# A change to a kernel

A Trainium2 kernel in Tile. Each change is traced through the code before it is run; then its result is given, and at the end why.

## The inputs

From the reference program:

~~~python
D_MODEL = 1024
BATCH = 1
SEQ = 256
DEPTH = 2
D_FF = 2816
FFN_RES_SCALE = 0.5
RMS_EPS = 1e-6
PLE_DIM = 256
QBLK = 128
A_HEADS = 8
A_KV_HEADS = 2
A_GROUP = A_HEADS // A_KV_HEADS
A_HEAD_DIM = 64
WINDOW = 128
B_HEADS = 8
B_Q_LORA = 256
B_KV_LORA = 128
B_NOPE_DIM = 64
B_ROPE_DIM = 32
B_V_DIM = 64
ROPE_THETA = 10000.0
C_HEADS = 16
C_HEAD_DIM = 64
FORGET_BIAS_CENTER = 3.0
N_EVEN = (DEPTH + 1) // 2
N_ODD = DEPTH // 2
EVEN_IN_SPLITS = (A_HEADS * A_HEAD_DIM, A_KV_HEADS * A_HEAD_DIM, A_KV_HEADS * A_HEAD_DIM, B_Q_LORA, B_KV_LORA, B_ROPE_DIM)
EVEN_IN_DIM = A_HEADS * A_HEAD_DIM + 2 * A_KV_HEADS * A_HEAD_DIM + B_Q_LORA + B_KV_LORA + B_ROPE_DIM
EVEN_MIX_DIM = A_HEADS * A_HEAD_DIM + B_HEADS * B_V_DIM
ODD_MIX_DIM = C_HEADS * C_HEAD_DIM
ODD_IN_DIM = 3 * ODD_MIX_DIM + C_HEADS
DEPTH_2 = 1
N_MEM = 256
EPS = 1e-6
NEG = -1e30
MOBA_HEADS = 8
MOBA_HD = 64
MOBA_WIDTH = MOBA_HEADS * MOBA_HD
MOBA_BLOCK = 256
MOBA_TOPK = 3
Q_CHUNK = 128
GMLP_GROUPS = 8
def setup_inputs(seed=0):
    out = dict(first_inputs(seed))
    for name, value in second_inputs(seed + 1).items():
        if name != "x":
            out[name + "_2"] = value
    return out
def setup_inputs(seed=0):
    import zlib
    import numpy as np
    out = dict(_drawn_inputs(seed))
    spreads = {}
    factors = {'ple_norm': 2.811,
     'ev_sinks': 3.7,
     'ev_cq_norm': 4.412,
     'ev_ckv_norm': 3.123,
     'norm_mix_g_2': 4.866,
     'gmlp_norm_g_2': 8.0,
     'norm_xa_g_2': 8.0,
     'norm_mem_g_2': 8.0,
     'norm_ffn_g_2': 30.88,
     'final_g_2': 31.968}
    for name, (base, spread) in spreads.items():
        noise = np.random.default_rng([zlib.crc32(name.encode()), seed]).standard_normal(out[name].shape)
        drawn = base * np.exp(spread * noise) if base else spread * noise
        out[name] = __import__('jax').numpy.asarray(drawn.astype(out[name].dtype))
    for name, factor in factors.items():
        out[name] = (out[name] * factor).astype(out[name].dtype)
    return out
~~~

## The kernel

This version passes the check below. Parts that the changes do not touch are left out, as marked.

~~~python
import numpy as np
import concourse.bass as bass
import concourse.tile as tile
from concourse import mybir
F = mybir.dt.float32
R = mybir.dt.float32r
I32 = mybir.dt.int32
U32 = mybir.dt.uint32
I16 = mybir.dt.int16
B16 = mybir.dt.bfloat16
H16 = mybir.dt.float16
AF = mybir.ActivationFunctionType
OP = mybir.AluOpType
AX = mybir.AxisListType
D = 1024
S = 256
FF = 2816
NCH = FF // 256
# ... lines 19 to 40 left out
def size(dt):
    return 2 if dt in (I16, B16, H16) else 4
class Buf:
    __slots__ = ("shape", "dt", "tag", "slot", "space", "real")
    def __init__(self, shape, dt, tag, slot, space):
        self.shape, self.dt, self.tag, self.slot, self.space, self.real = list(shape), dt, tag, slot, space, None
class View:
    __slots__ = ("buf", "ops", "rows", "at", "dtype")
    def __init__(self, buf, ops, rows, at, dtype):
        self.buf, self.ops, self.rows, self.at, self.dtype = buf, ops, rows, at, dtype
    @property
    def shape(self):
        return (self.rows, *self.at.shape)
    def then(self, name, a, k, at, rows=None, dtype=None):
        return View(self.buf, self.ops + ((name, a, k),), rows or self.rows, at, dtype or self.dtype)
    def __getitem__(self, i):
        i = i if isinstance(i, tuple) else (i,)
        return self.then("__getitem__", (i,), {}, self.at[i[1:]], len(range(self.rows)[i[0]]))
    def unsqueeze(self, i):
        return self.then("unsqueeze", (i,), {}, np.expand_dims(self.at, i - 1))
    def to_broadcast(self, shape):
        return self.then("to_broadcast", (list(shape),), {}, np.broadcast_to(self.at, shape[1:]))
    def bitcast(self, dt):
        a, old, new = self.at, size(self.dtype), size(dt)
        if new < old:
            a = np.stack([a, a + new], -1).reshape(*a.shape[:-1], -1)
        elif new > old:
            a = a[..., ::new // old]
        return self.then("bitcast", (dt,), {}, a, dtype=dt)
    def rearrange(self, pattern, **sizes):
        def parse(side):
            out, group = [], None
            for w in side.replace("(", " ( ").replace(")", " ) ").split():
                if w == "(":
                    group = []
                elif w == ")":
                    out, group = out + [group], None
                elif group is None:
                    out.append([w])
                else:
                    group.append(w)
            return out[1:]
        left, right = (parse(s) for s in pattern.split("->"))
        n = dict(sizes)
        for names, d in zip(left, self.at.shape):
            known = int(np.prod([n[x] for x in names if x in n]))
            for x in names:
                n.setdefault(x, d // known)
        flat = [x for g in left for x in g]
        a = self.at.reshape([n[x] for x in flat]).transpose([flat.index(x) for g in right for x in g])
        return self.then("rearrange", (pattern,), sizes, a.reshape([int(np.prod([n[x] for x in g])) for g in right]))
    def parts(self):
        return np.unique(self.at // 256).tolist()
    def get(self):
        x = self.buf.real
        for name, a, k in self.ops:
            x = getattr(x, name)(*a, **k)
        return x
class Dram(View):
    __slots__ = ()
    def then(self, name, a, k, *_):
        return Dram(self.buf, self.ops + ((name, a, k),), 1, self.at, self.dtype)
    def __getitem__(self, i):
        return self.then("__getitem__", (i,), {})
    def rearrange(self, pattern, **sizes):
        return self.then("rearrange", (pattern,), sizes)
class Ins:
    __slots__ = ("eng", "op", "a", "k", "outs", "reads", "group")
    def __init__(self, eng, op, a, k, outs, reads, group):
        self.eng, self.op, self.a, self.k, self.outs, self.reads, self.group = eng, op, a, k, outs, reads, group
    def emit(self, nc):
        real = {k: v.get() if isinstance(v, View) else v for k, v in self.k.items()}
        return getattr(getattr(nc, self.eng), self.op)(*[v.get() if isinstance(v, View) else v for v in self.a], **real)
class Recorder:
    def __init__(self):
        self.ins, self.group, self.count = [], 0, {}
    def __getattr__(self, engine):
        if engine.startswith("__"):
            raise AttributeError(engine)
        return Engine(self, engine)
    def tile(self, shape, dt, tag, bufs, space):
        k = self.count[tag] = self.count.get(tag, -1) + 1
        b = Buf(shape, dt, tag, k % bufs, space)
        if space == "dr":
            return Dram(b, (), 1, np.zeros(1, int), dt)
        at = (np.arange(int(np.prod(shape[1:]))) * size(dt)).reshape(shape[1:])
        return View(b, (), shape[0], at, dt)
class Engine:
    def __init__(self, rec, name):
        self.rec, self.name = rec, name
    def __getattr__(self, method):
        def call(*a, **k):
            outs = [k[x] for x in ("out", "accum_out") if x in k] + ([] if "out" in k else [a[0]])
            reads = [x for x in (*a, *k.values()) if isinstance(x, View) and not any(x is y for y in outs)]
# ... lines 135 to 140 stand in the diff
        self.fn, self.cost, self.blocks, self.deps, self.side = fn, cost, list(blocks), list(deps), side
        self.back = back
        self.piece, self.end = None, 1e9
def cut(x, w):
    return x.rearrange("p (a b) -> p a b", b=w)
def gap(cost):
    return Unit(None, cost)
def close(units):
    out, wait = [], 0.0
    for u in units:
        if u.fn is None:
            wait += u.cost
            continue
        if wait and out:
            u.deps.append((out[-1], wait))
        wait = 0.0
# ... lines 157 to 159 left out
        out.append(u)
    return out
class Body:
    def __init__(self, tc, ap):
        self.tc, self.nc, self.ap = tc, Recorder(), ap
        self.ev, self.od, self.xa, self.m2, self.pe, self.xu = {}, {}, {}, {}, {}, {}
    def sb(self, shape, dt, tag, bufs=1):
        return self.nc.tile(shape, dt, tag, bufs, "sb")
    def slot(self, tag, bufs, n, dt=F):
        return self.sb([128, n], dt, tag, bufs)
    def short(self, dt=F):
        return self.slot("s", 10, 512, dt)
    def ps(self, shape, tag):
        bufs = 2 if tag[0] == "a" else 1
        full = self.nc.tile([128, 512], F, tag, bufs, "ps")
# ... lines 175 to 178 left out
        elif len(shape) == 4:
            v = v.rearrange("p (a b c) -> p a b c", a=shape[1], b=shape[2])
        return v
    def defer(self, fn, wait=0.0):
        self.pending.append((self.end + wait, fn))
# ... lines 184 to 188 left out
    def lin(self, t, key, nk, cols, getx, tag, done, group=None):
# ... lines 190 to 192 left out
        for k0 in range(0, nk, per):
            ks = list(range(k0, min(nk, k0 + per)))
            def fn(wv, ks=ks):
                if ks[0] == 0:
                    st["ps"] = self.ps([128, w], tag)
# ... lines 198 to 200 left out
                if ks[-1] == nk - 1:
                    self.defer(lambda: done(st["ps"]))
            yield Unit(fn, 3 * w * len(ks) / 2380.0, [(key, k, tuple(cols)) for k in ks])
    def lin2(self, t, key, nk, getx, tags, done, last_split=True):
        st = {}
        n = nk - 2 if last_split else nk
        for k in range(n):
            def fn(wv, k=k):
# ... lines 209 to 213 left out
                if k == nk - 1:
                    self.defer(lambda: (done(0, st[0]), done(1, st[1])))
            yield Unit(fn, 1.28, [(key, k, ((0, 512),)), (key, k, ((512, 512),))])
        if not last_split:
            return
        for hf in range(2):
            def fn(wv, hf=hf):
                if nk == 2:
                    st[hf] = self.ps([128, 512], tags[hf])
                for i, k in enumerate((nk - 2, nk - 1)):
                    xh, xl = getx(k)
                    self.mm3(st[hf], xh, xl, wv[i][0], wv[i][1], k == 0, k == nk - 1)
                self.defer(lambda: done(hf, st[hf]))
            yield Unit(fn, 1.28, [(key, nk - 2, ((512 * hf, 512),)), (key, nk - 1, ((512 * hf, 512),))])
    def rsqrt(self, ss, n, out, g=None):
        g = g or self.nc.gpsimd
        w = self.sb([128, 4], F, "rsq", 3)
        g.tensor_scalar(w[:, 0:1], ss, 1.0 / n, EPS, op0=OP.mult, op1=OP.add)
        g.tensor_scalar(w[:, 2:3].bitcast(I32), w[:, 0:1].bitcast(I32), -0.5, float(0x5F3759DF),
                        op0=OP.mult, op1=OP.add)
        g.tensor_scalar(w[:, 1:2], w[:, 0:1], -0.5, None, op0=OP.mult)
        y = w[:, 2:3]
        for i in range(3):
            g.tensor_scalar(w[:, 3:4], y, y, w[:, 1:2], op0=OP.mult, op1=OP.mult)
            z = out if i == 2 else w[:, 2:3]
            g.tensor_scalar(z, w[:, 3:4], 1.5, y, op0=OP.add, op1=OP.mult)
    def rsqrt2(self, ss, ns, out):
# ... lines 241 to 243 left out
        for i in range(2):
            g.tensor_scalar(v[:, i:i + 1], ss[:, i:i + 1], 1.0 / ns[i], EPS, op0=OP.mult, op1=OP.add)
        g.tensor_scalar(out.bitcast(I32), v.bitcast(I32), -0.5, float(0x5F3759DF), op0=OP.mult, op1=OP.add)
        g.tensor_scalar(xh, v, -0.5, None, op0=OP.mult)
        for i in range(3):
            g.tensor_tensor(u, out, out, op=OP.mult)
            g.tensor_tensor(u, u, xh, op=OP.mult)
            g.tensor_scalar(u, u, 1.5, None, op0=OP.add)
            g.tensor_tensor(out, out, u, op=OP.mult)
    def split_T(self, src, n, dh, dl, tag, gain=None, scale=None):
        nc = self.nc
        tp = self.ps([128, n, 128], tag)
        for j in range(n):
            nc.tensor.transpose(tp[:, j, :], src[:, 128 * j:128 * j + 128], self.ident)
        if gain is None:
            if scale is None:
                nc.scalar.activation(dh, tp, AF.Copy)
                nc.vector.tensor_tensor(dl, tp, dh.bitcast(F), op=OP.subtract)
            else:
                nc.scalar.activation(dh, tp, AF.Copy, scale=scale)
                nc.vector.scalar_tensor_tensor(dl, tp, scale, dh.bitcast(F), op0=OP.mult, op1=OP.subtract)
        else:
            for j in range(n):
                nc.scalar.activation(dh[:, j, :], tp[:, j, :], AF.Copy, scale=gain[:, j:j + 1])
            for j in range(n):
                nc.vector.scalar_tensor_tensor(dl[:, j, :], tp[:, j, :], gain[:, j:j + 1],
                                               dh[:, j, :].bitcast(F), op0=OP.mult, op1=OP.subtract)
# ... lines 271 to 275 left out
    def sumsq(self, src, n, ss=None):
        ss = self.sb([128, 1], F, "ss", 4) if ss is None else ss
        self.nc.scalar.activation(self.slot("junk", 1, 512).bitcast(mybir.dt.bfloat16)[:, :n], src, AF.Square,
                                  accum_out=ss)
# ... lines 280 to 283 left out
    def norm(self, t, name, src=None, rname="rs", pre=PRE, post=POST, tags="pa", fn=None, half=False):
        gi = 0 if name == "fin" else GAINS.index(name) * 8
        def part(hf):
            def run(_):
                gains = self.gfin if name == "fin" else self.gcols
                s = self.h[t] if src is None else src(t)
# ... lines 290 to 293 left out
        def stats(_):
            ss = self.sumsq(self.h[t] if src is None else src(t), 1024)
            self.rs[t] = self.sb([128, 1], F, f"{rname}{t}", 2)
            self.rsqrt(ss, 1024, self.rs[t])
            if half:
                self.half_rs(t)
            if fn is not None and t == 0:
                self.prime(fn)
        if name in EARLY:
            yield Unit(part(0), 0.43, back=[(2, SOON[0]), (1, SOON[1])])
            yield Unit(part(1), 0.43, back=[(2, SOON[2])])
        else:
            yield gap(pre)
            yield Unit(part(0), 0.43)
            yield Unit(part(1), 0.43)
        yield Unit(stats, 0.0)
        yield gap(post)
    def ffn(self, t, key, normname):
        nc = self.nc
        yield from self.norm(t, normname, fn=None if key == "ffa0" else AF.Silu)
# ... lines 314 to 316 left out
        def gu(c):
            def done(ps):
                w = self.short()
                sg = w[:, :256]
                nc.scalar.activation(sg, ps[:, :256], AF.Silu, scale=self.rs[t])
                act[c] = w[:, 256:512]
                nc.vector.scalar_tensor_tensor(act[c], ps[:, 256:], self.rs[t], sg, op0=OP.mult, op1=OP.mult)
            return list(self.lin(t, key + "gu", 8, [(256 * c, 256), (FF + 256 * c, 256)], self.getx(t), f"m{t}", done))
# ... lines 325 to 328 left out
        def dn(c):
            last = c == NCH - 1
            for i in range(2):
                def fn(wv, i=i):
# ... lines 333 to 335 left out
                    for j in range(2):
                        k, hf = (j, i) if last else (i, j)
                        self.mm3(acc[hf], h[:, k, :], l[:, k, :], wv[j][0], wv[j][1],
                                 c == 0 and k == 0, last and k == 1)
                    if last:
                        hs = self.h[t][:, 512 * i:512 * i + 512]
                        nc.vector.scalar_tensor_tensor(hs, acc[i], 0.5, hs, op0=OP.mult, op1=OP.add)
                if last:
                    b = [(key + "dn", 2 * c + j, ((512 * i, 512),)) for j in range(2)]
                else:
                    b = [(key + "dn", 2 * c + i, ((512 * j, 512),)) for j in range(2)]
# ... lines 347 to 369 left out
    def ple(self, t, i):
        nc = self.nc
        pp = {}
        def load(_):
# ... lines 374 to 376 left out
            nc.scalar.activation(pp["H"], raw, AF.Copy)
            nc.vector.tensor_tensor(pp["L"], raw, pp["H"].bitcast(F), op=OP.subtract)
# ... lines 379 to 381 left out
        ns = list(self.norm(t, f"ple_norm{i}", tags="mp", half=True))
# ... lines 383 to 386 left out
        def gdone(hf):
            def done(ps):
                th = self.sb([128, 512], F, "rope", 2)
                nc.scalar.activation(th, ps, AF.Tanh, scale=self.hr[t])
                nc.vector.scalar_tensor_tensor(th, th, 1.0, pp[hf], op0=OP.add, op1=OP.mult)
                hs = self.h[t][:, 512 * hf:512 * hf + 512]
                nc.vector.scalar_tensor_tensor(hs, th, 0.5, hs, op0=OP.mult, op1=OP.add)
            return done
        for hf in range(2):
            yield from self.lin(t, f"pleg{i}", 8, [(512 * hf, 512)], self.getx(t), f"{'mp'[hf]}{t}", gdone(hf))
    def attn(self, t, nh, nk, qk, v, hd, out, scale, mask, sink=None, cq=None, tags=("p", "m")):
# ... lines 398 to 403 left out
        def scores(g):
            def fn(_):
# ... lines 406 to 408 left out
                for b in range(0, 4, hb):
                    ps = self.ps([128, hb, K], f"a{t}")
                    for j in range(hb):
                        q, ks = qk(4 * g + b + j)
                        for c, kk in enumerate(ks):
                            nc.tensor.matmul(ps[:, j, 128 * c:128 * c + 128], q, kk, start=True, stop=True)
                    for j in range(b, b + hb):
                        m, o, i = mask(4 * g + j), s[j // hb][:, j % hb, :], ps[:, j - b, :]
                        if m is None:
                            m = self.mask[:, :128].unsqueeze(1).to_broadcast([128, nk, 128])
                            o, i = cut(o, 128), cut(i, 128)
                        nc.vector.tensor_tensor_reduce(
                            out=o, in0=i, in1=m, op0=OP.add, op1=OP.max, scale=scale, scalar=-3e38,
                            accum_out=mx[:, j:j + 1])
                    k = slice(b, b + hb)
                    if sink is not None:
                        nc.vector.tensor_tensor(mx[:, k], mx[:, k], sink(g)[:, k], op=OP.max)
                    if cq is not None:
                        nc.vector.tensor_tensor(sm[:, 3, k], mx[:, k], cq(g)[:, k], op=OP.add)
                        nc.vector.tensor_tensor(neg[:, k], cq(g)[:, k], sm[:, 3, k], op=OP.subtract)
                    else:
                        nc.vector.tensor_scalar(neg[:, k], mx[:, k], -1.0, None, op0=OP.mult)
                if sink is not None:
                    nc.gpsimd.tensor_tensor(sm[:, 3], sink(g), mx, op=OP.subtract)
                st[g] = (s, sm)
            return Unit(fn, 0.86 * nk)
        def exps(g, b):
            def fn(_):
                s, sm = st[g]
                neg, den = sm[:, 1], sm[:, 2]
                for j in range(b, b + hb):
                    e = s[j // hb][:, j % hb, :]
                    nc.scalar.activation(e, e, AF.Exp, bias=neg[:, j:j + 1], accum_out=den[:, j:j + 1])
                if sink is not None and b + hb == 4:
                    nc.scalar.activation(sm[:, 4], sm[:, 3], AF.Exp)
                    nc.gpsimd.tensor_tensor(den, den, sm[:, 4], op=OP.add)
# ... lines 445 to 453 left out
        def trans(g):
            def fn(_):
                s, _ = st[g]
                pT = []
                for i, b in enumerate(range(0, 4, hb)):
                    tp = self.ps([128, hb, nk, 128], f"{tags[i % len(tags)]}{t}")
                    for j in range(hb):
                        for c in range(nk):
                            nc.tensor.transpose(tp[:, j, c, :], s[i][:, j, 128 * c:128 * c + 128], self.ident)
                    p = self.sb([128, 512], F, "pTs", 4).rearrange("p (a b c) -> p a b c", a=hb, b=nk)
# ... lines 464 to 485 left out
        S, W, T, P = ([f(g) for g in range(ng)] for f in (scores, weights, trans, pv))
        E = [[exps(g, b) for b in range(0, 4, hb)] for g in range(ng)]
# ... lines 488 to 511 left out
        sb = cs[:, 1].unsqueeze(1).to_broadcast([128, nh, half])
# ... lines 513 to 517 left out
    def heads_T(self, src, w, n, dst, tag):
        nc = self.nc
        tp = self.ps([128, n, 128], tag)
# ... lines 521 to 523 left out
    def residual(self, t):
        def done(hf, ps):
# ... lines 526 to 528 left out
    def even(self, t):
        nc = self.nc
        yield from self.norm(t, "mix_norm0")
        V = self.ev.setdefault(t, {})
# ... lines 533 to 584 left out
        a = list(self.attn(
            t, 8, t + 1, aqk, lambda h: [self.ev[c]["av"][:, 64 * (h // 4):64 * (h // 4) + 64] for c in range(t + 1)],
            64, self.outT(t), 0.125,
            mask=lambda h: self.alibi[:, h, 128 * (1 - t):], sink=lambda g: self.sinks[:, 4 * g:4 * g + 4],
# ... lines 589 to 621 left out
        _, _, W0, T0, P0, W1, T1, P1 = a
# ... lines 623 to 628 left out
    def sb_later(self, V, key, shape, tag, bufs):
        def get():
            if key not in V:
                V[key] = self.sb(shape, F, tag, bufs)
            return V[key]
        return get
    def odd(self, t):
        nc = self.nc
        yield from self.norm(t, "mix_norm1")
        V = self.od.setdefault(t, {})
# ... lines 639 to 648 left out
        def cat(nm, hf, w):
            def done(ps):
# ... lines 651 to 657 left out
        def vdone(hf):
            def done(ps):
# ... lines 660 to 684 left out
        def outs(c, n):
# ... lines 686 to 704 left out
        kT, qT = ([catT(nm, g) for g in range(4)] for nm in "kq")
# ... lines 706 to 714 left out
    def memkv(self, t):
        nc = self.nc
        V = self.xa.setdefault(t, {})
# ... lines 718 to 728 left out
        def half(hf):
# ... lines 730 to 766 left out
    def mix2(self, t):
        nc = self.nc
        V = self.m2.setdefault(t, {})
# ... lines 770 to 772 left out
        def qk(nm):
            def done(ps):
# ... lines 775 to 794 left out
        def gelu(nm):
            def done(ps):
# ... lines 797 to 807 left out
        def outs(c, n):
# ... lines 809 to 830 left out
        def gate(nm, hf):
            def done(ps):
# ... lines 833 to 848 left out
        order = [a[0], 1, a[1], 1, a[2], 1, a[3], 2, a[4], 1, a[5], 1, a[6], 2, a[7], 3, [Unit(sgu, 0.86)], 3,
# ... lines 850 to 857 left out
        def branch(nm):
            def done(hf, ps):
# ... lines 860 to 886 left out
    def cross(self, t, mk, kT, mv):
        nc = self.nc
        V = self.xa[t]
# ... lines 890 to 901 left out
        def qT(_):
# ... lines 903 to 910 left out
        if t == 1:
            for u in (self.xu[0][0], a[0][0]):
                u.deps.append((kT, 0.6))
            for u in (self.xu[0][1], a[3][0]):
                u.deps.append((mv[-1], 0.8))
# ... lines 916 to 948 left out
    def weights(self, units):
        self.pieces = []
        cur = 0
        for u in units[0]:
# ... lines 953 to 956 left out
            if not self.pieces or cur + w > PIECE:
                self.pieces.append([])
# ... lines 959 to 970 left out
        self.items = []
        for j in range(128 + DAHEAD):
            if j >= DAHEAD:
                self.items.append(("U", j - DAHEAD))
            if j < 128:
                self.items.append(("D", j))
        n = len(self.pieces)
        self.slots = [p % NHL for p in range(n)] + [m % NP for m in range(len(self.items))]
        last = {}
        self.prev = []
        for p, sl in enumerate(self.slots):
            self.prev.append(last.get(sl, -1))
            last[sl] = p
    def pack(self, get):
        out = np.empty(self.offs[-1], np.float32)
        for p, off, n in zip(self.pieces, self.offs, self.widths):
            v = out[off:off + 128 * n].reshape(128, n)
            c = 0
            for key, k, cols in p:
                for c0, w in cols:
                    v[:, c:c + w] = get(key)[128 * k:128 * k + 128, c0:c0 + w]
                    c += w
        return out
    def load_piece(self, p):
# ... lines 995 to 998 left out
        else:
            w = PIECE
            kind, j = self.items[p - n]
            src = self.ap["wdn"][j] if kind == "D" else self.ap["wup"][:, j, :]
        raw = self.sb([128, PIECE], F, "raw", NRAW)[:, :w]
        self.nc.sync.dma_start(raw, src)
        self.raw[p] = raw
    def split(self, p):
        nc = self.nc
        while self.next_load < len(self.slots) and self.next_load < p + NRAW:
# ... lines 1009 to 1013 left out
        nc.scalar.activation(h, src, AF.Copy)
        d = w - self.share
        nc.vector.tensor_tensor(l[:, :d], src[:, :d], h[:, :d].bitcast(F), op=OP.subtract)
        if self.share:
            nc.gpsimd.tensor_tensor(l[:, d:], src[:, d:], h[:, d:].bitcast(F), op=OP.subtract)
        self.hl[p] = (h, l)
    def prefetch(self, upto, oldest):
        while self.next_split < len(self.slots) and self.next_split <= upto and self.prev[self.next_split] < oldest:
            self.split(self.next_split)
            self.next_split += 1
    def run_units(self, units):
        pos = [0, 0]
        pe, split = 0.0, 0.0
        ready = {}
        need = []
        for t in range(2):
            n, last = [0] * (len(units[t]) + 1), len(self.pieces)
            n[-1] = last
            for i in range(len(units[t]) - 1, -1, -1):
                if units[t][i].piece is not None:
                    last = units[t][i].piece[0]
                n[i] = last
            need.append(n)
        def oldest():
            return min(need[0][pos[0]], need[1][pos[1]])
        def prefetch(upto):
# ... lines 1040 to 1042 left out
            for p in range(n, self.next_split):
                split = max(split, pe) + SPLIT[0]
                ready[p] = split + SPLIT[1]
        def start(t):
# ... lines 1047 to 1050 left out
            if u.piece is not None:
# ... lines 1052 to 1054 left out
                r = max(r, ready[p] if p in ready else max(pe, split) + SPLIT[2])
            return r
        self.pending = []
        def flush(now):
            due = sorted((x for x in self.pending if x[0] <= now + 0.01), key=lambda x: x[0])
            self.pending = [x for x in self.pending if x[0] > now + 0.01]
            for x in due:
                x[1]()
        def sides(t):
            while pos[t] < len(units[t]) and units[t][pos[t]].side:
                u = units[t][pos[t]]
                u.end = max(d.end + w for d, w in u.deps)
                self.pending.append((u.end, lambda f=u.fn: f(None)))
                pos[t] += 1
        while pos[0] < len(units[0]) or pos[1] < len(units[1]):
# ... lines 1070 to 1077 left out
            if u.piece is not None:
# ... lines 1079 to 1081 left out
                for b in u.blocks:
                    w = sum(x[1] for x in b[2])
                    wv.append((h[:, c:c + w], l[:, c:c + w]))
# ... lines 1085 to 1095 left out
    def peer_q(self, t):
        nc = self.nc
        V = self.pe.setdefault(t, {})
# ... lines 1099 to 1110 left out
        def qdone(c):
            def done(ps):
                V["q", c] = cut(self.slot("qT", 4, 512), 128)
                nc.scalar.activation(V["q", c], cut(ps, 128), AF.Copy, scale=self.rs[t])
            return done
        def qT(c):
            def fn(_):
                V["qT", c] = cut(self.slot("pTs", 4, 512), 128)
                self.heads_T(V.pop(("q", c)), 128, 4, V["qT", c], f"{'m' if c == 3 else 'p'}{t}")
            return Unit(fn, 0.4)
        def best(c):
            def fn(_):
                if c == 0:
                    w = self.slot("C1", 2, 1040)
# ... lines 1125 to 1129 left out
                q = V.pop(("qT", c))
                for j in range(4):
                    nc.tensor.matmul(ps[:, j, :], q[:, j, :], self.subT[:, 4 * c + j, :], start=True, stop=True)
                nc.scalar.activation(V["s"][:, 4 * c:4 * c + 4], ps, AF.Copy)
# ... lines 1134 to 1136 left out
        for c in range(4):
            us = list(self.lin(t, "peer_q", 8, [(512 * c, 512)], self.getx(t), f"m{t}", qdone(c)))
            yield us[0]
            if c > 0:
                yield qT(c - 1)
# ... lines 1142 to 1152 left out
        yield qT(3)
# ... lines 1154 to 1161 left out
    def top16(self, srcs, n, v, iu):
        nc = self.nc
        mr = cut(self.slot("junk", 1, 512), 128)[:, :, :n]
        for j, x in enumerate(srcs):
            nc.vector.max(v[:, j, :8], x)
        for j, x in enumerate(srcs):
            nc.vector.match_replace(out=mr[:, j], in_to_replace=v[:, j, :8], in_values=x, imm_value=-3e38)
        for j, x in enumerate(srcs):
            nc.vector.max_index(iu[:, j, :8], v[:, j, :8], x)
        for j, x in enumerate(srcs):
            nc.vector.max(v[:, j, 8:], mr[:, j])
        for j, x in enumerate(srcs):
            nc.vector.max_index(iu[:, j, 8:], v[:, j, 8:], mr[:, j])
    def peer_sel(self, t):
        nc = self.nc
        V = self.pe[t]
        def cand(_):
            w = self.slot("C2", 2, 1040)
# ... lines 1180 to 1186 left out
            for a in range(8):
                n = PAIRS[a]
                for eng, d, x in ((nc.vector, V["c"], v), (nc.gpsimd, V["e"], f)):
                    eng.tensor_tensor(d[:, :, o:o + n], x[:, :, 1, :n],
                                      x[:, :, 0, a:a + 1].to_broadcast([128, 8, n]), op=OP.add)
                o += n
            for eng, d, x in ((nc.vector, V["c"], v), (nc.gpsimd, V["e"], f)):
                eng.tensor_tensor(d[:, :, o:], x[:, :, 0, 8:], x[:, :, 1, 0:1].to_broadcast([128, 8, 8]), op=OP.add)
            w = self.slot("V", 2, 1024)
            names = ["tv", "tp", "tf", "ex", "es", "ei", "i1"]
            for i, nm in enumerate(names):
                V[nm] = w[:, 128 * i:128 * i + 128]
            V["sum"], V["rec"] = w[:, 896:904], w[:, 904:912]
        def top(hs):
            def fn(_):
                self.top16([V["c"][:, h, :] for h in hs], NC, cut(V["tv"], 16)[:, hs[0]:hs[-1] + 1],
                           cut(V["tp"], 16).bitcast(U32)[:, hs[0]:hs[-1] + 1])
            return fn
        def exps(_):
            tv, ex = cut(V["tv"], 16), cut(V["ex"], 16)
            nc.vector.tensor_copy(V["tf"], V["tp"].bitcast(U32))
            nc.vector.tensor_tensor(ex, tv, tv[:, :, 0:1].to_broadcast([128, 8, 16]), op=OP.subtract)
            nc.scalar.activation(V["ex"], V["ex"], AF.Exp)
        def soft(_):
            ex = cut(V["ex"], 16)
            nc.vector.reduce_sum(V["sum"], ex, axis=AX.X)
            nc.vector.reciprocal(V["rec"], V["sum"])
            nc.vector.tensor_tensor(ex, ex, V["rec"].unsqueeze(2).to_broadcast([128, 8, 16]), op=OP.mult)
        def dec(h):
            def fn(_):
                eq = cut(self.slot("E", 2, 1024)[:, :16 * NC], NC)
                nc.vector.tensor_tensor(eq, self.iota[:, :NC].unsqueeze(1).to_broadcast([128, 16, NC]),
                                        cut(V["tf"], 16)[:, h, :].unsqueeze(2).to_broadcast([128, 16, NC]),
                                        op=OP.is_equal)
                nc.gpsimd.tensor_tensor(eq, eq, V["e"][:, h, :].unsqueeze(1).to_broadcast([128, 16, NC]), op=OP.mult)
                V["eq", h] = eq
            return fn
        def red(h):
            def fn(_):
                nc.vector.reduce_sum(cut(V["es"], 16)[:, h, :], V.pop(("eq", h)), axis=AX.X)
            return fn
        def fin(_):
            ei, i1 = V["ei"].bitcast(I32), V["i1"].bitcast(I32)
            nc.vector.tensor_copy(ei, V["es"])
            nc.vector.tensor_scalar(i1, ei, 7, None, op0=OP.logical_shift_right)
            nc.vector.tensor_scalar(ei, ei, 127, None, op0=OP.bitwise_and)
# ... lines 1233 to 1253 stand in the diff
        us.append(Unit(cand, (1.3, 2.6, 0)))
        us += [Unit(top(list(range(i, i + 4))), (2.45, 0, 0)) for i in range(0, 8, 4)]
        us.append(Unit(exps, (0.35, 0, 2.8)))
        for h in range(8):
            us.append(Unit(dec(h), (0.9, 1.9, 0)))
            if h > 0:
                us.append(Unit(red(h - 1), (0.9, 0, 0)))
            if h == 2:
                us.append(Unit(soft, (0.5, 0, 0)))
        us += [Unit(red(7), (0.9, 0, 0)), Unit(fin, (0.8, 0, 0))]
        return us, Unit(finT, (0.6, 0, 0.5), deps=[(us[-1], 3.0)])
# ... lines 1265 to 1285 stand in the diff
                X, Y = W.pop(("X", q)), W.pop(("Y", q))
# ... lines 1287 to 1293 stand in the diff
                nc.scalar.activation(W["st"][:, :, o:o + 4].rearrange("p i t -> p t i"), ps, AF.Copy)
                if q % 4 == 3:
                    nc.scalar.dma_start(self.coef[q // 4], W["st"])
            return fn
        Hs, Ps = [], []
        for q in range(64):
            d = [(ready[q // 32], 0.0)] + ([(Ps[q - 4], -9.0)] if q >= 4 else [])
            Hs.append(Unit(hot(q), (1.54, 0, 0), deps=d))
            Ps.append(Unit(prod(q), (0, 0, 0.52), deps=[(Hs[q], 1.5)]))
        Ps[4].deps.append((picked, -9.0))
        return Hs, Ps
    def load_coef(self, b):
        x = self.slot("KT", 2, 2048).rearrange("p (g i t) -> p g i t", g=16, i=8)
        self.nc.sync.dma_start(x, self.coef[:, :, 8 * b:8 * b + 8, :].rearrange("g p i t -> p g i t"))
        self.cb[b] = x
    def prep(self, j):
        nc = self.nc
        if j % 8 == 0:
            if j == 0 and 0 not in self.cb:
                self.load_coef(0)
            if j + 8 < 128:
                self.load_coef(j // 8 + 1)
        ca = self.slot("qT", 4, 512)[:, :256]
        nc.gpsimd.tensor_tensor(cut(ca, 16), cut(self.act.pop(j), 16), self.cb[j // 8][:, :, j % 8, :],
                                op=OP.mult)
        w = self.slot("pTs", 4, 512, R)
        h, l = w[:, :256], w[:, 256:]
        nc.scalar.activation(h, ca, AF.Copy)
        nc.vector.tensor_tensor(l, ca, h.bitcast(F), op=OP.subtract)
        self.ca[j] = h, l
    def experts(self):
        nc = self.nc
        n0 = len(self.pieces)
# ... lines 1327 to 1334 stand in the diff
        s1[0].deps.append((f0, -9.0))
        s1.append(f1)
        mixed = []
        for i, u in enumerate(Hs[:32]):
            mixed += [u] + s1[len(s1) * i // 32:len(s1) * (i + 1) // 32]
        bg = [Ps, s0 + [f0], mixed + Hs[32:]]
        free = [0.0] * 3
        def background(now):
            moved = True
            while moved:
                moved = False
                for us in bg:
                    if not us:
                        continue
                    u = us[0]
                    ready = max([now] + [d.end + w for d, w in u.deps])
                    if ready > now or any(c and x > now + SLACK for c, x in zip(u.cost, free)):
                        continue
                    for e, c in enumerate(u.cost):
                        if c:
                            free[e] = max(free[e], now) + c * BG[e]
                    u.end = max(x for x, c in zip(free, u.cost) if c)
                    us.pop(0).fn(None)
                    moved = True
        for m, (kind, j) in enumerate(self.items):
            self.share = SHARE if any(bg) else 0
            if m == DAHEAD - 1:
                now = 1e6
                while any(bg):
                    now += 20.0
                    background(now)
                for i in range(2):
                    self.prep(i)
            if kind == "U":
# ... lines 1369 to 1372 left out
                if j == 100:
                    self.fin_g = self.slot("E", 2, 1024)
# ... lines 1375 to 1416 left out
            if kind == "D" and j % 2 == 1:
                nc.scalar.activation(cut(pair, 256), ps, AF.Gelu_apprx_tanh)
            if any(bg):
                background(2.6 * (m + 1))
                filled = m
            elif 0 not in self.cb and m >= filled + 3:
                self.load_coef(0)
    def finish(self, t, hf, y):
        nc = self.nc
        if hf == 0:
            self.fin[t] = self.slot("ao", 2, 1024), self.sb([128, 2], F, "ss2", 2), self.sb([128, 1], F, "rf", 2)
        w, ss, _ = self.fin[t]
        c = slice(512 * hf, 512 * hf + 512)
        h = self.h[t][:, c]
        nc.vector.tensor_tensor(h, y[t, hf], h, op=OP.add)
# ... lines 1432 to 1435 left out
    def finish_r(self, t, eng):
        w, ss, r = self.fin[t]
        eng.tensor_tensor(ss[:, 0:1], ss[:, 0:1], ss[:, 1:2], op=OP.add)
        self.rsqrt(ss[:, 0:1], 1024, r, eng)
    def finish_out(self, t):
        nc = self.nc
        w, _, r = self.fin[t]
        for hf in range(2):
# ... lines 1444 to 1446 left out
            else:
                nc.scalar.activation(w[:, c], w[:, c], AF.Copy, scale=r)
            nc.sync.dma_start(self.ap["out"][128 * t:128 * t + 128, c], w[:, c])
    def constants(self):
        nc, ap = self.nc, self.ap
        def load(name, shape, src=None, bufs=1):
            x = self.sb(shape, F, "c_" + name, bufs)
            nc.sync.dma_start(x, ap[name] if src is None else src)
# ... lines 1455 to 1460 left out
        self.prime(AF.Silu)
# ... lines 1462 to 1474 left out
    def late_constants(self):
        load, bc, ap = self.load, self.bc, self.ap
        self.mask = load("mask", [128, 256])
# ... lines 1478 to 1487 left out
        self.iota = load("iota", [128, 128])
# ... lines 1489 to 1505 left out
    def build(self, units, experts=True):
        tc, nc, rec = self.tc, self.tc.nc, self.nc
        self.xH, self.xL, self.rs, self.hr, self.pp = {}, {}, {}, {}, {}
        self.raw, self.hl, self.next_load, self.next_split = {}, {}, 0, 0
        self.coef = rec.tile([16, 128, 128, 16], F, "coef", 1, "dr")
        self.constants()
        self.run_units(units)
        if experts:
            self.experts()
        with tc.tile_pool(name="sb", bufs=1) as sb, \
                tc.tile_pool(name="ps", bufs=1, space=bass.MemoryType.PSUM) as ps, \
                tc.tile_pool(name="dr", bufs=1, space=bass.MemoryType.DRAM) as dr, tc.manual_schedule():
            pools = {"sb": sb, "ps": ps, "dr": dr}
            for i in self.order(rec.ins):
                for v in i.outs + i.reads:
                    b = v.buf
                    if b.real is None:
                        b.real = pools[b.space].tile(b.shape, b.dt, name=b.tag, **(
# ... lines 1524 to 1530 stand in the diff
    q = np.arange(128)[:, None]
    kj = np.arange(256)[None, :]
    dist = q + 128 - kj
    c["mask"] = np.where(dist >= 0, 0.0, NEG).astype(np.float32)
    slopes = 2.0 ** (-8.0 * np.arange(1, 9) / 8)
    band = (dist >= 0) & (dist < 128)
    c["alibi"] = np.where(band[:, None, :], -8.0 * slopes[None, :, None] * dist[:, None, :], NEG).astype(np.float32)
    def cs(half, inv):
        ang = (np.arange(S, dtype=np.float32)[:, None] * inv[None, :].astype(np.float32)).astype(np.float32)
        return np.stack([np.cos(ang), np.sin(ang)], 1).astype(np.float32).reshape(2, 128, 2, half)
    c["csB"] = cs(16, 10000.0 ** (-np.arange(0, 32, 2) / 32.0))
    c["csM"] = cs(32, 10000.0 ** (-np.arange(32) / 32.0))
    c["iota"] = np.broadcast_to(np.arange(128, dtype=np.float32), (128, 128)).copy()
    c["triu"] = np.triu(np.ones((128, 128), np.float32))
    return c
def layouts(i):
# ... lines 1547 to 1592 left out
def kernel(**inputs):
# ... lines 1594 to 1597 left out
    with tile.TileContext(nc) as tc:
# ... lines 1599 to 1602 left out
        arrays["ws"] = body.pack(lambda key: w[key])
        arrays = {f"in_{n}_dram": np.ascontiguousarray(a) for n, a in arrays.items()}
        for n, a in arrays.items():
# ... lines 1606 to 1610 left out
~~~

## The check

Each version is built for the chip and then run in the instruction-level simulator with its race detector on. The run must end, and the outputs must be finite and agree with the reference within bounds. A version can fail by a data race, a semaphore race, a deadlock, NaN or inf, wrong values, a read of memory that it has not written, or a refusal by the build. The simulator fills memory that was never written with NaN and refuses most reads of bytes that still belong to an earlier tile. Tile gives a tile its slot at its first write; tiles of one tag take their slots in the order in which the code first writes them, while other ready work may be reordered; a deadlock over slots is found when the kernel is built.

## Change 1, to the kernel above

~~~diff
--- before.py
+++ after.py
@@ -135,6 +135,148 @@
             self.rec.ins.append(Ins(self.name, method, a, k, [x for x in outs if isinstance(x, View)], reads,
                                     self.rec.group))
         return call
+QUEUES = ("tensor", "vector", "scalar", "gpsimd", "sync")
+AFTER = {("tensor", "scalar"): 37, ("tensor", "vector"): 37, ("tensor", "gpsimd"): 80, ("tensor", "sync"): 27,
+         ("vector", "tensor"): 54, ("vector", "scalar"): 34, ("vector", "gpsimd"): 79, ("vector", "sync"): 27,
+         ("scalar", "tensor"): 52, ("scalar", "vector"): 33, ("scalar", "gpsimd"): 78, ("scalar", "sync"): 27,
+         ("gpsimd", "tensor"): 53, ("gpsimd", "vector"): 34, ("gpsimd", "scalar"): 33, ("gpsimd", "sync"): 27,
+         ("tensor", "tensor"): -1000, ("vector", "vector"): 35, ("scalar", "scalar"): 30, ("gpsimd", "gpsimd"): 100}
+LAND, WIRE = 2100, 220
+TABLE = 1283
+RUN = 6
+def columns(v):
+    return v.at.size
+def times(i):
+    views = i.outs + i.reads
+    n = max(columns(v) for v in views)
+    small = min(size(v.dtype) for v in views) == 2
+    ps = any(v.buf.space == "ps" for v in i.reads)
+    if i.op == "dma_start":
+        return 330, LAND
+    if i.eng == "tensor":
+        n = columns(i.outs[0])
+        if i.op == "transpose":
+            return 109, 272
+        if i.a[1].dtype == F:
+            return (223, 388) if n > 64 else (200, 380)
+        if n < 256:
+            return 112, 290
+        return 0.4427 * n + 5.8, 0.43 * n + 172
+    if i.eng == "vector":
+        if i.op in ("max", "max_index", "match_replace"):
+            b = n + 60
+        elif i.op in ("tensor_scalar", "tensor_copy") and not ps:
+            b = 0.54 * n + 120 if n > 4 else 80
+        elif small:
+            b = 0.53 * n + 65
+        elif n <= 32:
+            b = n + 80
+        else:
+            b = 1.04 * n + (80 if i.op == "tensor_tensor_reduce" or not ps else 110)
+        return b, b + (85 if n > 4 else 90)
+    if i.eng == "scalar":
+        b = 0.833 * n + (190 if "accum_out" in i.k else 100)
+        return b, b + (10 if "accum_out" in i.k else 105)
+    b = 2.3 * n + 250
+    return b, b
+def table(i, now):
+    f = i.a[2]
+    if f in (AF.Silu, AF.Gelu_apprx_tanh, AF.Exp, AF.Ln):
+        return {AF.Silu: "silu", AF.Gelu_apprx_tanh: "gelu", AF.Exp: "exp", AF.Ln: "ln"}[f]
+    return now
+class Plan:
+    def __init__(self, ins):
+        self.ins = ins
+        self.depend()
+        self.times = [times(i) for i in ins]
+    def depend(self):
+        writer, readers, users, last = {}, {}, {}, {}
+        self.before = []
+        for n, i in enumerate(self.ins):
+            d = set()
+            for v in i.outs + i.reads:
+                b = v.buf
+                if b not in users:
+                    users[b] = []
+                    d.update(users.get(last.get((b.tag, b.slot)), ()))
+                    last[b.tag, b.slot] = b
+            for v, write in [(v, False) for v in i.reads] + [(v, True) for v in i.outs]:
+                for p in v.parts():
+                    key = v.buf, p
+                    d.add(writer.get(key, n))
+                    if write:
+                        d.update(readers.get(key, ()))
+            for v in i.reads:
+                for p in v.parts():
+                    readers.setdefault((v.buf, p), []).append(n)
+            for v in i.outs:
+                for p in v.parts():
+                    writer[v.buf, p], readers[v.buf, p] = n, []
+            for v in i.outs + i.reads:
+                users[v.buf].append(n)
+            self.before.append(d - {n})
+    def runs(self):
+        out, last = [], -2
+        for n, i in enumerate(self.ins):
+            if (i.eng == "tensor" and last == n - 1 and len(out[-1]) < RUN
+                    and self.ins[last].outs[0].buf is i.outs[0].buf):
+                out[-1].append(n)
+            else:
+                out.append([n])
+            last = n if i.eng == "tensor" else last
+        return out
+    def order(self):
+        ins, runs = self.ins, self.runs()
+        of = {x: c for c, r in enumerate(runs) for x in r}
+        before = [set(of[y] for x in r for y in self.before[x]) - {c} for c, r in enumerate(runs)]
+        queue = None
+        for c, r in enumerate(runs):
+            if ins[r[0]].eng == "sync":
+                before[c] |= {queue} if queue is not None else set()
+                queue = c
+        after = [[] for _ in runs]
+        for c, b in enumerate(before):
+            for x in b:
+                after[x].append(c)
+        left = [len(b) for b in before]
+        usable = [0.0] * len(ins)
+        free = dict.fromkeys(QUEUES, 0.0)
+        waiting = {e: [] for e in QUEUES}
+        now, wire = "silu", 0.0
+        def ready(x):
+            e = ins[x].eng
+            return max([usable[y] + (AFTER[ins[y].eng, e] if ins[y].op != "dma_start" else 0)
+                        for y in self.before[x]], default=0.0)
+        def release(c):
+            waiting[ins[runs[c][0]].eng].append((ready(runs[c][0]), c))
+        for c, n in enumerate(left):
+            if not n:
+                release(c)
+        out = []
+        while len(out) < len(ins):
+            t, e = min((max(free[e], min(w)[0]), e) for e, w in waiting.items() if w)
+            c = min(c for r, c in waiting[e] if r <= t)
+            waiting[e] = [w for w in waiting[e] if w[1] != c]
+            for x in runs[c]:
+                i = ins[x]
+                busy, done = self.times[x]
+                s = max(free[e], ready(x))
+                if i.op == "dma_start":
+                    part = [v for v in i.outs + i.reads if v.buf.space != "dr"][0]
+                    wire = max(wire, s + LAND - 1500) + columns(part) * 512 / WIRE
+                    usable[x] = max(wire, s + LAND)
+                else:
+                    if e == "scalar":
+                        was, now = now, table(i, now)
+                        s += TABLE if was != now else 0
+                    usable[x] = s + done
+                free[e] = s + busy
+                out.append(x)
+            for d in after[c]:
+                left[d] -= 1
+                if not left[d]:
+                    release(d)
+        return [ins[x] for x in out]
 class Unit:
     __slots__ = ("blocks", "cost", "fn", "piece", "deps", "end", "side", "back")
     def __init__(self, fn, cost, blocks=(), deps=(), side=False, back=()):
@@ -1233,21 +1375,25 @@
             nc.vector.tensor_copy(V["tf"], i1)
             nc.vector.tensor_copy(V["es"], ei)
             w = self.slot("rope", 2, 512)
-            V["idx"] = cut(w[:, :128].bitcast(B16), 128)
-            V["pow"], V["m"] = w[:, 128:192].bitcast(B16), cut(w[:, 192:320].bitcast(H16), 128)
-            V["w"] = w[:, 320:448]
+            V["idx"] = w[:, :256].bitcast(B16).rearrange("p (q s i d) -> p q s i d", s=2, i=4, d=2)
+            V["m"] = w[:, 256:].bitcast(H16).rearrange("p (k t d) -> p k t d", k=2, d=2)
+            V["pow"], V["w"] = cut(V["tp"].bitcast(B16), 2), V["tv"]
         def finT(_):
             ps = self.ps([128, 3, 128], f"p{t}")
             for j, nm in enumerate(("tf", "es", "ex")):
                 nc.tensor.transpose(ps[:, j, :], V[nm], self.ident)
-            nc.scalar.activation(V["idx"], ps[:, :2, :], AF.Copy)
+            for j in range(2):
+                nc.scalar.activation(V["idx"][:, :, j], cut(ps[:, j, :], 4).unsqueeze(3).to_broadcast([128, 32, 4, 2]),
+                                     AF.Copy)
             nc.scalar.activation(V["w"], ps[:, 2, :], AF.Copy)
             bits = V["w"].bitcast(U32)
-            nc.vector.tensor_scalar(V["pow"].bitcast(I16), cut(V["w"].bitcast(I16), 2)[:, :, 1], 0x7F80, None,
+            nc.vector.tensor_scalar(V["pow"].bitcast(I16),
+                                    cut(V["w"].bitcast(I16), 2)[:, :, 1:2].to_broadcast([128, 128, 2]), 0x7F80, None,
                                     op0=OP.bitwise_and)
             nc.vector.tensor_scalar(bits, bits, 0x7FFFFF, 0x3F800000, op0=OP.bitwise_and, op1=OP.bitwise_or)
-            nc.vector.tensor_copy(V["m"][:, 0], V["w"])
-            nc.vector.tensor_tensor(V["m"][:, 1], V["w"], V["m"][:, 0], op=OP.subtract)
+            wide = V["w"].unsqueeze(2).to_broadcast([128, 128, 2])
+            nc.vector.tensor_copy(V["m"][:, 0], wide)
+            nc.vector.tensor_tensor(V["m"][:, 1], wide, V["m"][:, 0], op=OP.subtract)
         us = []
         for c in range(2, 4):
             us += [Unit(self.pick(t, c, i).fn, (2.05, 0, 0)) for i in range(2)]
@@ -1265,21 +1411,24 @@
     def peer_coef(self, ready, picked):
         nc = self.nc
         W = {}
-        iota = cut(self.mask.bitcast(B16), 4)
-        nc.gpsimd.tensor_copy(iota, self.iota.unsqueeze(2).to_broadcast([128, 128, 4]))
+        iota = cut(self.mask.bitcast(B16)[:, :128], 2)
+        nc.gpsimd.tensor_copy(iota, cut(self.iota, 2))
+        wide = [128, 8, 64, 2]
         def hot(q):
             def fn(_):
                 V = self.pe[q // 32]
                 c = slice(4 * q % 128, 4 * q % 128 + 4)
-                X = W["X", q] = self.slot("pTs", 4, 512).bitcast(B16).rearrange("p (s e i) -> p s e i", s=2, i=4)
-                Y = W["Y", q] = self.slot("qT", 4, 512).bitcast(H16).rearrange("p (s e i) -> p s e i", s=2, i=4)
-                nc.vector.tensor_tensor(X, iota.unsqueeze(1).to_broadcast([128, 2, 128, 4]),
-                                        V["idx"][:, :, c].unsqueeze(2).to_broadcast([128, 2, 128, 4]),
-                                        op=OP.is_equal)
-                nc.vector.tensor_tensor(Y, X[:, 1].unsqueeze(1).to_broadcast([128, 2, 128, 4]),
-                                        V["m"][:, :, c].unsqueeze(2).to_broadcast([128, 2, 128, 4]), op=OP.mult)
-                nc.vector.tensor_tensor(X[:, 0], X[:, 0], V["pow"][:, c].unsqueeze(1).to_broadcast([128, 128, 4]),
-                                        op=OP.mult)
+                X = W["X", q] = cut(self.slot("pTs", 4, 512).bitcast(B16), 128)
+                Y = W["Y", q] = self.slot("qT", 4, 512).bitcast(H16).rearrange("p (k i e) -> p k i e", k=2, i=4)
+                x = X.rearrange("p a (b d) -> p a b d", d=2)
+                nc.vector.tensor_tensor(x, iota.unsqueeze(1).to_broadcast(wide),
+                                        V["idx"][:, q % 32].rearrange("p s i d -> p (s i) d").unsqueeze(2)
+                                        .to_broadcast(wide), op=OP.is_equal)
+                half = [128, 4, 64, 2]
+                for k in range(2):
+                    nc.vector.tensor_tensor(Y[:, k].rearrange("p i (b d) -> p i b d", d=2), x[:, 4:],
+                                            V["m"][:, k, c].unsqueeze(2).to_broadcast(half), op=OP.mult)
+                nc.vector.tensor_tensor(x[:, :4], x[:, :4], V["pow"][:, c].unsqueeze(2).to_broadcast(half), op=OP.mult)
             return fn
         def prod(q):
             def fn(_):
@@ -1287,7 +1436,7 @@
                 ps = self.ps([128, 4, 128], f"p{q % 2}")
                 for i in range(4):
                     for k in range(2):
-                        nc.tensor.matmul(ps[:, i, :], X[:, 0, :, i], Y[:, k, :, i], start=k == 0, stop=k == 1)
+                        nc.tensor.matmul(ps[:, i, :], X[:, i, :], Y[:, k, i, :], start=k == 0, stop=k == 1)
                 if q % 4 == 0:
                     W["st"] = cut(self.slot("KT", 2, 2048), 16)
                 o = 4 * (q % 4)
@@ -1327,8 +1476,8 @@
         self.act, self.cb, self.ca, self.fin = {}, {}, {}, {}
         y, held = {}, {}
         ring = [(f"w{x}{i}", 1, 1024) for i in range(NP, NHL) for x in "HL"] + [("s", 10, 512)] * 10 + [("stage", 1, 2048)] \
-            + [("ao", 2, 1024)] * 2 + [("E", 2, 1024)] * 2 + [("V", 2, 1024)] * 2 + [("C1", 2, 1040)] * 2 \
-            + [("C2", 2, 1040)] * 2
+            + [("ao", 2, 1024)] * 2 + [("E", 2, 1024)] * 2 + [("C1", 2, 1040)] * 2 + [("C2", 2, 1040)] * 2 \
+            + [("V", 2, 1024)] * 2
         room, nring = [], 0
         (s0, f0), (s1, f1) = self.peer_sel(0), self.peer_sel(1)
         Hs, Ps = self.peer_coef((f0, f1), s1[3])
@@ -1524,7 +1673,7 @@
                             {} if b.space == "dr" else {"tag": f"{b.tag}.{b.slot}", "bufs": 1}))
                 i.emit(nc)
     def order(self, ins):
-        return ins
+        return Plan(ins).order()
 def consts():
     c = {}
     c["ident"] = np.eye(128, dtype=np.float32)
~~~

### Trace

1. The hunks in order.
 - Hunk 1 adds `times`, `table` and class `Plan`. It builds dependencies per (buffer, 256-byte part), groups up to 6 tensor instructions into a run, and list-schedules everything.
 - Hunk 2 changes `fin`/`finT`. `idx` becomes [128,32,2,4,2] bf16 and `m` [128,2,128,2] fp16, both in "rope". `pow` moves to `V["tp"]` and `w` to `V["tv"]`, both in tag "V".
 - Hunk 3 changes `hot`: pair-wide iota in `self.mask`, X as [128,8,128], Y as [128,2,4,128].
 - Hunk 4 changes the `prod` matmul operands.
 - Hunk 5 moves "V" to the end of the ring.
 - Hunk 6 makes `order` return `Plan(ins).order()`.

2. Shapes in `finT`. `w[:, :256].bitcast(B16)` gives 512 elements, and with s=2, i=4, d=2 q is 32. `V["idx"][:, :, j]` is [128,32,4,2]. The source `cut(ps[:, j, :], 4).unsqueeze(3)` broadcasts to that shape. ScalarE reads PSUM and writes SBUF, which is legal. `w[:, 256:]` gives 512 fp16 elements, exactly 2·128·2. `V["tp"].bitcast(B16)` gives 256, cut to [128,128,2]. All fit.

3. Are the new homes of `pow` and `w` free? `tv` was last read in `exps`, by the subtract, and `tp` by `tensor_copy(V["tf"], V["tp"]...)`. Both lie before `finT` in data order, and the part map records write-after-read. `pow` reads the high halves before `bits` is rewritten, and that edge is recorded too. Closed.

4. `hot` for q=0: `x` is [128,8,64,2]. Iota [128,64,2] broadcasts over a. `idx[:, 0]` becomes [128,8,2] and then [128,8,1,2]. Index a = 4s+i, so `x[:, 4:]` is the s=1 one-hot that multiplies `m`, and `x[:, :4]` is the s=0 one that multiplies `pow`. `prod` reads `X[:, i, :]` with i<4 and `Y[:, k, i, :]`. This is the same product as before. At q=33, `q % 32` is 1 and c is 4..8, which is consistent. The values agree.

5. Iota is now written into the first 128 bf16 of `self.mask`, and the only reads in `hot` are of those same bytes. Earlier attention reads of the mask are held by the readers map. Closed.

6. Ring: `V` now carries `pow` until the last `hot`, and moving "V" last delays its reuse. The lines that claim ring entries are left out, so nothing is settled there.

7. `Plan` lookups: `AFTER` holds all pairs that a non-DMA producer can form, and DMA producers bypass it. Sync runs are chained through `queue`. DRAM `coef` has a single part, so its writes chain. Runs merge only neighbours in recorded order, so they form no cycle. These hold.

8. Slot reuse is the next question. The lines are `if b not in users: users[b] = []` and `d.update(users.get(last.get((b.tag, b.slot)), ()))`. Only the first recorded instruction that touches a new buffer gets edges from the previous owner's users. Does a later instruction that writes another 256-byte part of the new buffer get any? Its `writer.get(key, n)` finds no writer for that part and its readers list is empty. It gets no edge to the old owner, nor to the new buffer's first write.

9. Candidate a: `prod` has 8 matmuls, and RUN = 6 leaves i=3 in a second run writing parts 6 and 7. That run depends on X and Y but not on the copy of prod q-2 from the same bank. It can go early only if the scalar copy lags the vector work, so this is possible but not certain.

10. Candidate b: `top16` takes `self.slot("junk", 1, 512)`, a single slot, on every call. `mr[:, j]` starts at byte 512·j, so j=0..3 lie in disjoint parts. `match_replace` j=0 gets the old-junk edges; j=1,2,3 get only the edges for `v` and `x`. Call A is heads 0–3 and call B is heads 4–7, recorded as consecutive units of one list.

11. Can B's j=1 be scheduled before A's last reads of its own `mr`? All of these are vector instructions, so gaps are needed. For `max`, `max_index` and `match_replace`, `times` gives busy b and done b+85, and `AFTER` adds 35. A dependent vector instruction is therefore ready 120 ns after the queue is free. Heads 0–3 of `tv` fill one part (4·64 bytes), so A's four `max` writes chain through write-after-write and leave gaps.

12. Run it by hand. B's `max` on head 4 writes the next part of `tv` and reads `V["c"]`, which is already complete when A starts. `c = min(c for r, c in waiting[e] if r <= t)` picks any ready instruction, so B's maxes can fill A's gaps. Then A's `match_replace` 0–3 go. A's `max_index` on `iu` chain again, since heads 0–3 of `tp` share a part. A's second `max`, which reads `mr`, must wait for all four because they read `v` in the part it writes. In those gaps B's `match_replace` j=0 is unreleased, as A's `mr` readers are not out yet, but B's j=1 is ready once B's maxes are done. It is emitted there.

13. Could interleaved foreground vector work fill every gap? It may fill some. However, `top16` runs for both row tiles and, by its cost, apparently in the picks too, with many gaps each. Nothing printed restores the edge.

14. Consequence: emission calls `pools[b.space].tile(...)` for tag `junk.0` with `"bufs": 1` at B's j=1. That write needs A's junk tile released, and release needs A's `nc.vector.max(v[:, j, 8:], mr[:, j])`, which now stands later in the same vector queue. `tc.manual_schedule()` makes VectorE issue its instructions in the emitted order, so the write waits on an instruction behind itself. That is a cycle over a slot, found at build.

15. Weighing: the operand rewrites hold. The missing slot edges in `depend` are the fault, nearly sure to be met in `top16` and possible in `prod`. The forecast is a deadlock when the kernel is built. The remaining doubt is that unseen surrounding work fills the gaps in the estimated schedule.

Verdict before the run: it deadlocks (chance of passing: 22 in 100).

### Result

The version deadlocked.

~~~text
DeadlockException: Deadlock detected!
Tile junk_11527 (needed by I-11528, InstMatchReplace from kernel.py::113) is waiting for a slot of tag 'junk.0' of pool 'sb' (bufs=1); all of that tag's slots are held by junk_11523.
Tile raw_11547 (needed by I-11548, InstDMACopy from kernel.py::113) is waiting for a slot of tag 'raw.1' of pool 'sb' (bufs=1); all of that tag's slots are held by raw_11405.
If the tiles on a line above must be live at the same time, raise bufs= for their tag or give some of them another tag.
  line 1747, in kernel: with tile.TileContext(nc) as tc:
~~~

## Trying a fix

Steps 8 and 10 to 14 found this: junk_11527, needed by InstMatchReplace I-11528, waits for junk.0, held by junk_11523. raw_11547 likely follows from the stalled queue. The same part-only ordering leaves PSUM groups of one bank free to swap, so both are mended.

~~~diff
--- before.py
+++ after.py
@@ -91,5 +91,5 @@
         return self.then("rearrange", (pattern,), sizes, a.reshape([int(np.prod([n[x] for x in g])) for g in right]))
     def parts(self):
-        return np.unique(self.at // 256).tolist()
+        return [0] if self.buf.space == "ps" else np.unique(self.at // 256).tolist()
     def get(self):
         x = self.buf.real
@@ -191,5 +191,5 @@
         self.times = [times(i) for i in ins]
     def depend(self):
-        writer, readers, users, last = {}, {}, {}, {}
+        writer, readers, users, last, former = {}, {}, {}, {}, {}
         self.before = []
         for n, i in enumerate(self.ins):
@@ -198,7 +198,7 @@
                 b = v.buf
                 if b not in users:
-                    users[b] = []
-                    d.update(users.get(last.get((b.tag, b.slot)), ()))
+                    users[b], former[b] = [], users.get(last.get((b.tag, b.slot)), ())
                     last[b.tag, b.slot] = b
+                d.update(former[b])
             for v, write in [(v, False) for v in i.reads] + [(v, True) for v in i.outs]:
                 for p in v.parts():
~~~

Every access to a new buffer now follows every recorded use of the former owner, so no slot is claimed early. PSUM writes keep their recorded order inside a bank, so a start cannot clear an open group's bits. All added edges point backwards and form no cycle. Left as risks are reuse of ring entries in left-out lines and a values fault in the rewritten operands that the deadlock hid. Chance of passing: 83 in 100.

The patched version passed the check.

The run confirms that the deadlock is gone; the patched version was not run on a chip. The `former` edges cure the slot fault. The `parts` hunk adds more order than that fault needs and was not tested alone, so it stays unproven that a start could have cleared an open group's bits without it. It gives up free ordering between disjoint parts of one PSUM buffer, such as independent transposes.

## Why change 1 failed

The rule comes from how Tile places tiles: it gives a slot at a tile's first write, so, with each engine's emitted order kept by `tc.manual_schedule()`, every use of the slot's former tile on an engine has to stand before any access to the new one on that engine. `depend` stated this only for the first recorded access, while its other edges go by 256-byte part. Before the change `order` returned `ins`, and the recorded order itself kept later writes behind the old tile's uses.

On a chip. The build stops while the instructions are being ordered, so no program exists and nothing reaches a chip.

The trace in hindsight. Step 8 decided it, and steps 10 to 14 carried it to the right tag and kind of instruction.

Step 12's sketch, "Then A's `match_replace` 0–3 go", likely does not describe the reported pair: between the two junk tiles only three ids remain (11524 to 11526), too few for four replaces, if ids count in emission order. The message does not say which call the holder came from, or which of its accesses was outstanding.

The doubt in steps 13 and 15, that other vector work fills the gaps, is settled against. Step 9's second fault, the late matmul run in `prod`, was not seen in a run; the patched version closes it with `d.update(former[b])`. Step 6 rested on left-out lines.

To carry over. When a scheduler that reorders instructions tracks dependencies by parts of a buffer, check that every write into a reused slot, not just the first recorded access, is ordered after all users of the slot's former tile.
